# A change to a kernel

A Trainium2 kernel in Tile. Each change is traced through the code before it is run; then its result is given, and at the end why.

## The reference

~~~python
import jax, jax.numpy as jnp
from jax import lax
import numpy as np
D_MODEL = 1024
BATCH = 1
SEQ = 2048
DEPTH = 1
MIX_W = D_MODEL
POOL_W = MIX_W // 2
POOL_GROUPS = 4
POOL_GC = POOL_W // POOL_GROUPS
POOL_WINDOWS = (2, 4, 8, 16)
RWKV_C = MIX_W - POOL_W
HEAD_N = 64
N_HEAD = RWKV_C // HEAD_N
DECAY_LORA = 64
ICLR_LORA = 64
GATE_LORA = 128
SHIFT_COLS = 3 * RWKV_C + DECAY_LORA + ICLR_LORA + GATE_LORA
IN_COLS = POOL_W + SHIFT_COLS
D_FF = ((8 * D_MODEL // 3 + 255) // 256) * 256
RMS_EPS = 1e-6
GN_EPS = 64e-5
kernel_name = "hybrid_pool_rwkv7_adaln_block"
def _rmsnorm(x, g):
    xf = x.astype(jnp.float32)
    y = xf * lax.rsqrt(jnp.mean(xf * xf, axis=-1, keepdims=True) + RMS_EPS)
    return (y * g.astype(jnp.float32)).astype(x.dtype)
def _modulate(h, shift, scale):
    return h * (1.0 + scale[:, None, :]) + shift[:, None, :]
def _token_shift(z):
    return jnp.pad(z, ((0, 0), (1, 0), (0, 0)))[:, :-1]
def _pool_mixer(u, pool_w, pool_scale):
    B, T, _ = u.shape
    uf = u.astype(jnp.float32).reshape(B, T, POOL_GROUPS, POOL_GC)
    cs = jnp.cumsum(uf, axis=1)
    t = jnp.arange(T)
    pooled = []
    for gi, w in enumerate(POOL_WINDOWS):
        csg = cs[:, :, gi]
        prev = jnp.pad(csg, ((0, 0), (w, 0), (0, 0)))[:, :T]
        cnt = jnp.minimum(t + 1, w).astype(jnp.float32)[None, :, None]
        pooled.append((csg - prev) / cnt)
    d = (jnp.stack(pooled, axis=2) - uf).astype(u.dtype)
    y = jnp.einsum('btgc,gcd->btgd', d, pool_w).reshape(B, T, POOL_W)
    return y * pool_scale
def _rwkv7_step(S, inp):
    r, w, k, v, a_vec, b_vec = inp
    sa = jnp.einsum('bhij,bhj->bhi', S, a_vec)
    S = S * w[:, :, None, :] + sa[..., None] * b_vec[:, :, None, :] + v[..., None] * k[:, :, None, :]
    y = jnp.einsum('bhij,bhj->bhi', S, r)
    return S, y
def _rwkv7_mixer(z, w0, w_decay_up, a0, w_iclr_up, w_gate_up, k_k, k_a, r_k, lnx_w, lnx_b):
    B, T, _ = z.shape
    f32 = jnp.float32
    cuts = np.cumsum([RWKV_C, RWKV_C, RWKV_C, DECAY_LORA, ICLR_LORA])
    r, k, v, xw, xa, xg = jnp.split(z, [int(i) for i in cuts], axis=-1)
    w_log = -jax.nn.softplus(-(w0 + jnp.tanh(xw) @ w_decay_up)) - 0.5
    decay = jnp.exp(-jnp.exp(w_log.astype(f32)))
    a = jax.nn.sigmoid(a0 + xa @ w_iclr_up)
    g = jax.nn.sigmoid(xg) @ w_gate_up
    heads = lambda t_: t_.astype(f32).reshape(B, T, N_HEAD, HEAD_N)
    kk = heads(k * k_k)
    kk = kk / jnp.maximum(jnp.sqrt(jnp.sum(kk * kk, axis=-1, keepdims=True)), 1e-12)
    k = k * (1.0 + (a - 1.0) * k_a)
    rh, kh, vh, wh, ah = heads(r), heads(k), heads(v), heads(decay), heads(a)
    tm = lambda t_: jnp.moveaxis(t_, 1, 0)
    S0 = jnp.zeros((B, N_HEAD, HEAD_N, HEAD_N), f32)
    _, y = lax.scan(_rwkv7_step, S0, (tm(rh), tm(wh), tm(kh), tm(vh), tm(-kk), tm(kk * ah)))
    y = jnp.moveaxis(y, 0, 1)
    mu = jnp.mean(y, axis=-1, keepdims=True)
    var = jnp.mean(jnp.square(y - mu), axis=-1, keepdims=True)
    yn = ((y - mu) * lax.rsqrt(var + GN_EPS)).reshape(B, T, RWKV_C) * lnx_w + lnx_b
    bonus = jnp.sum(rh * kh * r_k.astype(f32).reshape(N_HEAD, HEAD_N), axis=-1, keepdims=True) * vh
    out = (yn + bonus.reshape(B, T, RWKV_C)) * g
    return out.astype(z.dtype)
def setup_inputs(seed: int = 0) -> dict:
    key = jax.random.key(seed)
    ks = iter(jax.random.split(key, 32))
    f32 = jnp.float32
    nrm = lambda shape, s: jax.random.normal(next(ks), shape, f32) * s
    uni = lambda shape, lo, hi: jax.random.uniform(next(ks), shape, f32, lo, hi)
    L, D, C = DEPTH, D_MODEL, RWKV_C
    return {
        "x": nrm((BATCH, SEQ, D), 1.0),
        "c": nrm((BATCH, D), 1.0),
        "ada_w": nrm((L, D, 6 * D), D ** -0.5),
        "ada_b": nrm((L, 6 * D), 0.02),
        "norm1_g": 1.0 + nrm((L, D), 0.02),
        "w_in": nrm((L, D, IN_COLS), D ** -0.5),
        "mu_shift": uni((L, SHIFT_COLS), 0.05, 0.95),
        "pool_w": nrm((L, POOL_GROUPS, POOL_GC, POOL_GC), POOL_GC ** -0.5),
        "pool_scale": 1.0 + nrm((L, POOL_W), 0.1),
        "w0": uni((L, C), -6.0, -1.0),
        "w_decay_up": nrm((L, DECAY_LORA, C), 0.5 * DECAY_LORA ** -0.5),
        "a0": nrm((L, C), 0.1),
        "w_iclr_up": nrm((L, ICLR_LORA, C), 0.5 * ICLR_LORA ** -0.5),
        "w_gate_up": nrm((L, GATE_LORA, C), GATE_LORA ** -0.5),
        "k_k": 0.85 + nrm((L, C), 0.02),
        "k_a": 1.0 + nrm((L, C), 0.02),
        "r_k": nrm((L, C), 0.1),
        "lnx_w": 1.0 + nrm((L, C), 0.02),
        "lnx_b": nrm((L, C), 0.02),
        "w_out": nrm((L, MIX_W, D), MIX_W ** -0.5),
        "norm2_g": 1.0 + nrm((L, D), 0.02),
        "w_ffn_gu": nrm((L, D, 2 * D_FF), D ** -0.5),
        "w_ffn_down": nrm((L, D_FF, D), D_FF ** -0.5),
        "final_g": 1.0 + nrm((D,), 0.02),
    }
def reference(x, c, ada_w, ada_b, norm1_g, w_in, mu_shift, pool_w, pool_scale, w0, w_decay_up, a0,
              w_iclr_up, w_gate_up, k_k, k_a, r_k, lnx_w, lnx_b, w_out, norm2_g, w_ffn_gu,
              w_ffn_down, final_g):
    c_act = jax.nn.silu(c)
    for i in range(DEPTH):
        mod = c_act @ ada_w[i] + ada_b[i]
        sh1, sc1, g1, sh2, sc2, g2 = jnp.split(mod, 6, axis=-1)
        h = _modulate(_rmsnorm(x, norm1_g[i]), sh1, sc1)
        z = h @ w_in[i]
        u_pool = z[..., :POOL_W]
        zr = z[..., POOL_W:]
        zr = zr + (_token_shift(zr) - zr) * mu_shift[i]
        y_pool = _pool_mixer(u_pool, pool_w[i], pool_scale[i])
        y_rwkv = _rwkv7_mixer(zr, w0[i], w_decay_up[i], a0[i], w_iclr_up[i], w_gate_up[i],
                              k_k[i], k_a[i], r_k[i], lnx_w[i], lnx_b[i])
        mix = jnp.concatenate([y_pool, y_rwkv], axis=-1) @ w_out[i]
        x = x + g1[:, None, :] * mix
        h2 = _modulate(_rmsnorm(x, norm2_g[i]), sh2, sc2)
        gate, up = jnp.split(h2 @ w_ffn_gu[i], 2, axis=-1)
        x = x + g2[:, None, :] * ((jax.nn.silu(gate) * up) @ w_ffn_down[i])
    return _rmsnorm(x, final_g)
_drawn_inputs = setup_inputs
def setup_inputs(seed=0):
    import zlib
    import numpy as np
    out = dict(_drawn_inputs(seed))
    spreads = {}
    factors = {'norm1_g': 4.846,
     'w_decay_up': 10.176,
     'a0': 5.698,
     'k_a': 3.525,
     'lnx_w': 200.0,
     'lnx_b': 200.0,
     'norm2_g': 20.513,
     'final_g': 24.374,
     'pool_scale': 6.029,
     'k_k': 64.0}
    for name, (base, spread) in spreads.items():
        noise = np.random.default_rng([zlib.crc32(name.encode()), seed]).standard_normal(out[name].shape)
        drawn = base * np.exp(spread * noise) if base else spread * noise
        out[name] = __import__('jax').numpy.asarray(drawn.astype(out[name].dtype))
    for name, factor in factors.items():
        out[name] = (out[name] * factor).astype(out[name].dtype)
    return out
~~~

## The kernel

This version passes the check below. Parts that the changes do not touch are left out, as marked.

~~~python
import math
import concourse.bass as bass
import concourse.tile as tile
from concourse import mybir
F32 = mybir.dt.float32
F32R = mybir.dt.float32r
AF = mybir.ActivationFunctionType
ALU = mybir.AluOpType
PSUM = bass.MemoryType.PSUM
DRAM = bass.MemoryType.DRAM
D = 1024
T = 2048
KT = D // 128
TB = 512
NB = T // TB
CH = 64
NC = TB // CH
FT = 22
NZ = 18
WINS = (2, 4, 8, 16)
DEC = -0.5 * math.exp(-0.5)
COLS = {}
# ... lines 23 to 29 left out
NCOLS = _o
CONSTS = {}
# ... lines 32 to 35 left out
NCONST = _o
OUT_PLAN = (
# ... lines 38 to 43 left out
OUT_ORDER = [o for step in OUT_PLAN for o in step]
def build(tc, io):
    nc = tc.nc
    V, S, G, P, Q = nc.vector, nc.scalar, nc.gpsimd, nc.tensor, nc.sync
    dram = tc.alloc_tile_pool(name="dram", bufs=1, space=DRAM)
    keep = tc.alloc_tile_pool(name="keep", bufs=1)
    wp = tc.alloc_tile_pool(name="wp", bufs=1)
    col = keep.tile([128, NCOLS], F32, name="col")
    Q.dma_start(col, io["cols"])
    cst = keep.tile([128, NCONST], F32, name="cst")
    Q.dma_start(cst, io["consts"])
    def C(n):
        o, w = CONSTS[n]
        return cst[:, o : o + w]
    def K(n, i=None):
        o, w = COLS[n]
        return col[:, o : o + w] if i is None else col[:, o + i : o + i + 1]
    ident = C("id")
    one1 = keep.tile([128, 1], F32, name="one1")
    G.memset(one1, 1.0)
    sums = keep.tile([128, 3, 128], F32R, name="sums")
    raw = wp.tile([128, 8, 128], F32, tag="wraw", bufs=3, name="sums0")
# ... lines 66 to 68 left out
    bd, cmat, ones = (sums[:, i, :] for i in range(3))
    dAR = [dram.tile([NC, 128, 4, 128], F32, name=f"dAR{b}") for b in range(NB)]
    dBH = [dram.tile([NC, 128, 4, 128], F32, name=f"dBH{b}") for b in range(NB)]
    dGM = [dram.tile([NC, 128, 4, 2, 128], F32, name=f"dGM{b}") for b in range(NB)]
    dN = [dram.tile([128, 32, 32], F32, name=f"dN{b}") for b in range(NB)]
    dV = dram.tile([128, 4, 64 + T], F32, name="dV")
    dBV = [dram.tile([128, 4, TB], F32, name=f"dBV{b}") for b in range(NB)]
    dG = [dram.tile([128, 4, TB], F32, name=f"dG{b}") for b in range(NB)]
    dPM = [dram.tile([128, 4, TB], F32, name=f"dPM{b}") for b in range(NB)]
    dX2 = [dram.tile([128, KT, TB], F32, name=f"dX2{b}") for b in range(NB)]
    pcs = keep.tile([128, NB * NC, 4], F32, name="pcs")
    def wload(src, n=8):
        raw = wp.tile([128, 8, 128], F32, tag="wraw", bufs=3, name="wraw")
        Q.dma_start(raw[:, :n, :], src)
        return raw
    def wsplit(raw, n=8):
        hi = wp.tile([128, 8, 128], F32R, tag="whi", bufs=2, name="whi")
        lo = wp.tile([128, 8, 128], F32R, tag="wlo", bufs=2, name="wlo")
        S.copy(hi[:, :n, :], raw[:, :n, :])
        V.tensor_tensor(lo[:, :n, :], raw[:, :n, :], hi[:, :n, :].bitcast(F32), op=ALU.subtract)
        return hi, lo
# ... lines 90 to 107 left out
    def mm3(ps, w, x, start, stop):
        P.matmul(ps, w[0], x[0], start=start, stop=False)
        P.matmul(ps, w[0], x[1], start=False, stop=False)
        P.matmul(ps, w[1], x[0], start=False, stop=stop)
    def mm2(ps, w, x):
        P.matmul(ps, w, x[0], start=True, stop=False)
        P.matmul(ps, w, x[1], start=False, stop=True)
    def parts(pool, tag, src, bufs, n=TB, eng=None):
        hi = pool.tile([128, n], F32R, tag=tag, name="hi", bufs=bufs)
        lo = pool.tile([128, n], F32R, tag=tag, name="lo", bufs=bufs)
        S.copy(hi, src)
        (eng or V).tensor_tensor(lo, src, hi.bitcast(F32), op=ALU.subtract)
        return hi, lo
    eps = keep.tile([128, 2], F32, name="eps")
    G.memset(eps[:, 0:1], 1e-6)
    G.memset(eps[:, 1:2], 64e-5)
    cact = keep.tile([128, 8], F32, name="cact")
    th8 = keep.tile([128, 8], F32, name="th8")
# ... lines 126 to 128 left out
    omm = keep.tile([128, 14], F32, name="omm")
    V.tensor_scalar(omm, K("mu"), -1.0, 1.0, op0=ALU.mult, op1=ALU.add)
    halves = keep.tile([128, 16], F32, name="halves")
# ... lines 132 to 136 left out
    mod = keep.tile([128, 48], F32, name="mod")
    gs = keep.tile([128, 16], F32, name="gs")
    G1, G2 = gs[:, 0:8], gs[:, 8:16]
    def ada_steps(acc, psum, ptag, pbufs, j, tile_of):
        for k in range(KT):
            w = tile_of(k)
            if k == 0:
                V.tensor_scalar(acc, w, cact[:, k : k + 1], None, op0=ALU.mult)
            else:
                V.scalar_tensor_tensor(acc, w, cact[:, k : k + 1], acc, op0=ALU.mult, op1=ALU.add)
            yield
        ps = psum.tile([128, TB], F32, tag=ptag, name="ada", bufs=pbufs)
        for m in range(8):
            P.matmul(ps[:, m : m + 1], acc[:, m * 128 : m * 128 + 128], one1, start=True, stop=True)
        V.tensor_tensor(mod[:, 8 * j : 8 * j + 8], ps[:, 0:8], K("ab")[:, 8 * j : 8 * j + 8], op=ALU.add)
    def rms_scale(pool, psum, ptag, pbufs, xs):
        acc = pool.tile([128, TB], F32, tag="acc", name="acc", bufs=1)
        for k in range(KT):
            if k == 0:
                S.square(acc, xs[k])
            else:
                sq = pool.tile([128, TB], F32, tag="nt", name="sq", bufs=2)
                S.square(sq, xs[k])
                G.tensor_tensor(acc, acc, sq, op=ALU.add)
        ps = psum.tile([128, TB], F32, tag=ptag, name="ms", bufs=pbufs)
        mm2(ps, ones, parts(pool, "hl2", acc, 2))
        rs = pool.tile([128, TB], F32, tag="rs", name="rs", bufs=1)
        S.activation(rs, ps, AF.Ln, bias=eps[:, 0:1], scale=1.0 / D)
        S.activation(rs, rs, AF.Exp, scale=-0.5)
        return rs
    def norm(xs, rs, gain):
        for k in range(KT):
            V.scalar_tensor_tensor(xs[k], xs[k], gain[:, k : k + 1], rs, op0=ALU.mult, op1=ALU.mult)
    def split(xs, shift, hh, hl):
        for k in range(KT):
            sh = shift[:, k : k + 1]
            S.activation(hh[:, k, :], xs[k], AF.Identity, bias=sh)
            V.scalar_tensor_tensor(hl[:, k, :], xs[k], sh, hh[:, k, :].bitcast(F32), op0=ALU.add, op1=ALU.subtract)
    def invert(pool, N):
        W = pool.tile([128, 32, 32], F32, name="W", bufs=1)
        G.memset(W, 0.0)
        G.memset(W.rearrange("p a b -> p (a b)")[:, 0:1024:33], 1.0)
        for t in range(31, 0, -1):
            n = 32 - t
            tmp = pool.tile([128, 256], F32, tag="itmp", name="itmp", bufs=2)
            tv = tmp[:, : t * n].rearrange("p (s c) -> p s c", c=n)
            V.tensor_tensor(
                tv,
                N[:, t, 0:t].unsqueeze(2).to_broadcast([128, t, n]),
                W[:, t, t:32].unsqueeze(1).to_broadcast([128, t, n]),
                op=ALU.mult,
            )
            V.tensor_tensor(W[:, 0:t, t:32], W[:, 0:t, t:32], tv, op=ALU.add)
        return W
    p0 = tc.alloc_tile_pool(name="p0", bufs=1, reuse_waits="tile")
    ps0 = tc.alloc_tile_pool(name="ps0", bufs=1, space=PSUM)
    def load_x(b):
        xs = []
        for k in range(KT):
            xt = p0.tile([128, TB], F32, tag="xt", name="xt", bufs=8)
            Q.dma_start(xt, io["xT"][k, :, b * TB : (b + 1) * TB])
            xs.append(xt)
        return xs
    def ada_first(j, tags):
        acc = p0.tile([128, 1024], F32, tag="W", name="aacc", bufs=1)
        big = []
        for i, tag in enumerate(tags):
            t = p0.tile([128, 4, 1024], F32, tag=tag, name="adaw")
            for k in range(4):
                Q.dma_start(t[:, k, :], io["ada"][j, 4 * i + k].rearrange("p a b -> p (a b)"))
            big.append(t)
        return ada_steps(acc, ps0, "lo", 2, j, lambda k: big[k // 4][:, k % 4, :])
    first = ada_first(1, ("hh", "hl"))
    xs = load_x(0)
    for _ in first:
        pass
    V.scalar_tensor_tensor(G1, mod[:, 8:16], 1.0, K("n1"), op0=ALU.add, op1=ALU.mult)
    first = ada_first(0, ("gm", "hh"))
    rs = rms_scale(p0, ps0, "lo", 2, xs)
    norm(xs, rs, G1)
    for _ in first:
        pass
    def ada_rest():
        for j in (2, 3, 4, 5):
            acc = p0.tile([128, 1024], F32, tag="W", name="aacc", bufs=1)
            yield from ada_steps(acc, ps0, "lo", 2, j, lambda k: wload(io["ada"][j, k]).rearrange("p a b -> p (a b)"))
        V.scalar_tensor_tensor(G2, mod[:, 32:40], 1.0, K("n2"), op0=ALU.add, op1=ALU.mult)
    rest = ada_rest()
    zv = p0.tile([128, 4, 64], F32, tag="tmp", name="zv", bufs=5)
    G.memset(zv, 0.0)
    Q.dma_start(dV[:, :, 0:64], zv)
    lw = wload(io["lora"]).rearrange("p a b -> p (a b)")
    lwh, lwl = parts(p0, "lw", lw, 2, n=1024)
    pw = p0.tile([128, 4, 128], F32, tag="tmp", name="pw", bufs=5)
    Q.dma_start(pw, io["poolw"])
    pwh, pwl = parts(p0, "pw", pw.rearrange("p a b -> p (a b)"), 2)
    carry = [p0.tile([128, 16], F32, name=f"carry{i}") for i in range(2)]
    halo = [p0.tile([128, 4, 16], F32, name=f"halo{i}") for i in range(2)]
    G.memset(carry[0], 0.0)
    G.memset(halo[0], 0.0)
    gmask = C("gm").unsqueeze(1).to_broadcast([128, 4, 128])
    for b in range(NB):
        hh = p0.tile([128, KT, TB], F32R, name="hh")
        hl = p0.tile([128, KT, TB], F32R, name="hl")
        split(xs, mod[:, 0:8], hh, hl)
        def project(ct):
            w = next(stream)
            ps = ps0.tile([128, TB], F32, tag="mm", name="z", bufs=4)
            for k in range(KT):
                mm3(ps, (w[0][:, k, :], w[1][:, k, :]), (hh[:, k, :], hl[:, k, :]), k == 0, k == KT - 1)
            if b >= 2:
                next(rest, None)
            return ps
        def tmp_tile(name):
            return p0.tile([128, TB], F32, tag="tmp", name=name, bufs=5)
        def small_psum(name):
            return ps0.tile([128, TB], F32, tag="lo", name=name, bufs=2)
        def shifted(ct, tag, bufs=1):
            j = ct - 4
            ps = project(ct)
            t1 = tmp_tile("t1")
            S.activation(t1, ps, AF.Copy, scale=omm[:, j : j + 1])
            z = p0.tile([128, TB], F32, tag=tag, name=tag, bufs=bufs)
            prev, new = carry[b % 2], carry[(b + 1) % 2]
            V.scalar_tensor_tensor(z[:, 1:TB], ps[:, 0 : TB - 1], K("mu", j), t1[:, 1:TB], op0=ALU.mult, op1=ALU.add)
            V.scalar_tensor_tensor(z[:, 0:1], prev[:, j : j + 1], K("mu", j), t1[:, 0:1], op0=ALU.mult, op1=ALU.add)
            V.tensor_copy(new[:, j : j + 1], ps[:, TB - 1 : TB])
            return z
        ds = []
        def pool_out(g):
            pm = small_psum("pm")
            c0 = slice(g * 128, g * 128 + 128)
            mm3(pm, (pwh[:, c0], pwl[:, c0]), ds[g], True, True)
            yp = tmp_tile("yp")
            S.activation(yp, pm, AF.Copy, scale=K("ps", g))
            Q.dma_start(dPM[b][:, g, :], yp)
        def pool_mixer():
            for g in range(4):
                w = WINS[g]
                ps = project(g)
                ub = p0.tile([128, 16 + TB], F32, name="ub", bufs=2)
                G.tensor_copy(ub[:, 0:16], halo[b % 2][:, g, :])
                S.copy(ub[:, 16:], ps)
                G.tensor_copy(halo[(b + 1) % 2][:, g, :], ub[:, TB : TB + 16])
                cur = ub
                s = 1
                while s < w:
                    nxt = p0.tile([128, 16 + TB], F32, tag="ua", name="ua", bufs=2)
                    lo = 2 * s - 1
                    G.tensor_tensor(nxt[:, lo:], cur[:, lo:], cur[:, lo - s : 16 + TB - s], op=ALU.add)
                    cur, s = nxt, 2 * s
                d = tmp_tile("d")
                V.scalar_tensor_tensor(d, cur[:, 16:], 1.0 / w, ub[:, 16:], op0=ALU.mult, op1=ALU.subtract)
                if b == 0:
                    ic = C("ic")[:, 16 * g : 16 * g + 16]
                    V.tensor_tensor(d[:, 0:16], cur[:, 16:32], ic, op=ALU.mult)
                    V.tensor_tensor(d[:, 0:16], d[:, 0:16], ub[:, 16:32], op=ALU.subtract)
                if g:
                    pool_out(g - 1)
                ds.append(parts(p0, "dp", d, 4))
            pool_out(3)
        if b + 1 < NB:
            pool_mixer()
        xwa = shifted(16, "zv_", 2)
        xg = shifted(17, "zr", 2)
        S.activation(xwa[0:64, :], xwa[0:64, :], AF.Tanh)
        lah, lal = parts(p0, "la", xwa, 2)
        S.activation(xg, xg, AF.Tanh, scale=0.5)
        V.tensor_scalar(xg, xg, 0.5, 0.5, op0=ALU.mult, op1=ALU.add)
        lgh, lgl = parts(p0, "lg", xg, 2)
        if b + 1 < NB:
            xs = load_x(b + 1)
            rs = rms_scale(p0, ps0, "lo", 2, xs)
            norm(xs, rs, G1)
        N = p0.tile([128, 32, 32], F32, name="N")
        for ct in range(4):
# ... lines 313 to 317 left out
            c1 = slice(512 + ct * 128, 512 + ct * 128 + 128)
            pd = small_psum("pd")
            mm3(pd, (lwh[0:64, c0], lwl[0:64, c0]), (lah[0:64, :], lal[0:64, :]), True, True)
            thd = p0.tile([128, TB], F32, tag="tm2", name="thd", bufs=4)
            S.activation(thd, pd, AF.Tanh, bias=w0h[:, ct : ct + 1], scale=0.5)
            pa = small_psum("pa")
            mm3(pa, (lwh[64:128, c0], lwl[64:128, c0]), (lah[64:128, :], lal[64:128, :]), True, True)
            tha = p0.tile([128, TB], F32, tag="tm2", name="tha", bufs=4)
            S.activation(tha, pa, AF.Tanh, bias=a0h[:, ct : ct + 1], scale=0.5)
            pg = small_psum("pg")
            mm3(pg, (lwh[:, c1], lwl[:, c1]), (lgh, lgl), True, True)
            gt = tmp_tile("gt")
            S.copy(gt, pg)
            Q.dma_start(dG[b][:, ct, :], gt)
            sq = tmp_tile("sqk")
            S.activation(sq, zk, AF.Square, scale=K("kk", ct))
            pn = small_psum("pn")
            mm2(pn, bd, parts(p0, "hl2", sq, 2, eng=G))
            rn = p0.tile([128, TB], F32, tag="tm2", name="rn", bufs=4)
            V.tensor_scalar(rn, pn, 1e-24, None, op0=ALU.max)
# ... lines 338 to 340 left out
            cum = p0.tile([128, TB], F32, tag="tm2", name="cum", bufs=4)
            V.tensor_tensor_scan(cum, C("sm"), thd, 0.0, op0=ALU.mult, op1=ALU.add)
            cum3 = cum.rearrange("p (c t) -> p c t", t=CH)
            pp = p0.tile([128, NC, CH + 1], F32, name="pp")
            G.memset(pp[:, :, 0:1], 1.0)
            S.activation(pp[:, :, 1 : CH + 1], cum3, AF.Exp, scale=DEC)
            pi = p0.tile([128, NC, CH], F32, name="pi")
            S.activation(pi, cum3, AF.Exp, scale=-DEC)
            G.tensor_copy(pcs[:, b * NC : (b + 1) * NC, ct : ct + 1], pp[:, :, CH : CH + 1])
            kn = p0.tile([128, TB], F32, name="kn")
            V.scalar_tensor_tensor(kn, zk, K("kk", ct), rn, op0=ALU.mult, op1=ALU.mult)
            kn3 = kn.rearrange("p (c t) -> p c t", t=CH)
            ar = p0.tile([128, NC, 2, CH], F32, tag="ar", name="ar")
            bk = p0.tile([128, NC, 2, CH], F32, tag="bk", name="bk")
# ... lines 355 to 358 left out
            q = p0.tile([128, TB], F32, name="q")
# ... lines 360 to 365 left out
            bh = p0.tile([128, NC, 128], F32, name="bh")
            G.tensor_tensor(bh, bk2, pp[:, :, CH : CH + 1].to_broadcast([128, NC, 128]), op=ALU.mult)
            Q.dma_start(dBH[b][:, :, ct, :].rearrange("c p t -> p c t"), bh)
            V.scalar_tensor_tensor(q, zr, K("rk", ct), q, op0=ALU.mult, op1=ALU.mult)
            pb = small_psum("pb")
            mm2(pb, bd, parts(p0, "hl2", q, 2, eng=G))
            bv = tmp_tile("bv")
            V.tensor_tensor(bv, pb, zvv, op=ALU.mult)
            Q.dma_start(dBV[b][:, ct, :], bv)
            if ct % 2 == 0:
                gm = p0.tile([128, 2, NC, 2, 128], F32, name="gm")
            for hf in range(2):
                for par in range(2):
                    ps = ps0.tile([128, 4, 128], F32, tag="gr", name="gr", bufs=2)
                    r = slice(64 * par, 64 * par + 64)
                    for c in range(4):
                        P.matmul(ps[:, c, :], bk2[r, 4 * hf + c, :], ar2[r, 4 * hf + c, :], start=True, stop=True)
                    V.tensor_tensor(gm[:, ct % 2, 4 * hf : 4 * hf + 4, par, :], ps, gmask, op=ALU.mult)
            Q.dma_start(
                dGM[b][:, :, ct].rearrange("c p a t -> p c (a t)"), gm[:, ct % 2].rearrange("p c a t -> p c (a t)")
            )
            if ct % 2 == 1:
                g5 = gm.rearrange("p x c a t -> p (x c a) t")
                for bi in range(2):
                    q0 = 64 * bi + 32 * (ct // 2)
                    r = slice(32 * bi, 32 * bi + 32)
                    V.transpose(N[q0 : q0 + 32, :, :], g5[r, :, r].rearrange("p u t -> p t u"))
        if b + 1 == NB:
            pool_mixer()
        if b == 0:
            Q.dma_start(dN[0], invert(p0, N))
        else:
            Q.dma_start(dN[b], N)
    for _ in rest:
        pass
    ps0.release()
    p0.release()
    p1 = tc.alloc_tile_pool(name="p1", bufs=2, reuse_waits="tile")
    ps1 = tc.alloc_tile_pool(name="ps1", bufs=1, space=PSUM, reuse_waits="tile")
    Sb = [p1.tile([128, 4, 128], F32, name=f"Sb{i}", bufs=1) for i in range(2)]
    G.memset(Sb[0], 0.0)
    G.memset(Sb[1], 0.0)
    MT = [p1.tile([64, 4, NC, 2, 64], F32, name=f"MT{i}", bufs=1) for i in range(2)]
    for m in MT:
        G.memset(m[32:64].rearrange("p a c h t -> p (a c h) t")[:, :, 0:32], 0.0)
    def diagonals(b):
        N = p1.tile([128, 32, 32], F32, name="N1", bufs=1)
        Q.dma_start(N, dN[b])
        W = invert(p1, N) if b else N
        mt = MT[b % 2]
        mu = mt.rearrange("p a c h t -> p (a c h) t")
        m11 = p1.tile([32, 4, NC, 2, 32], F32, name="m11", bufs=1)
        mm = m11.rearrange("p a c h t -> p (a c h) t")
        for g in range(2):
            us = slice(32 * g, 32 * g + 32)
            for bi in range(2):
                q0 = 64 * bi + 32 * g
                r = slice(32 * bi, 32 * bi + 32)
                V.transpose(mu[r, us, r].rearrange("p u c -> p c u"), W[q0 : q0 + 32].rearrange("p s c -> p c s"))
            V.transpose(mm[:, us, :].rearrange("p u j -> p j u"), W[32 * g : 32 * g + 32])
        return mt, m11
    def chunk(b, c, mt, m11, yh, yl):
        cc = b * NC + c
        sb, sn = Sb[cc % 2], Sb[(cc + 1) % 2]
        g = p1.tile([128, 8, 128], F32, tag="cg", name="cg", bufs=3)
        Q.dma_start(g, dGM[b][c].rearrange("p x a t -> p (x a) t"))
        a = p1.tile([128, 4, 128], F32, tag="car", name="car")
        Q.dma_start(a, dAR[b][c])
        bh = p1.tile([128, 4, 128], F32, tag="cbh", name="cbh")
        Q.dma_start(bh, dBH[b][c])
        v = p1.tile([128, 4, 128], F32, tag="cv", name="cv")
        Q.dma_start(v, dV[:, :, cc * CH : cc * CH + 128])
        qs = p1.tile([64, 8, 32], F32, tag="qs", name="qs")
        ps = ps1.tile([128, 8, 32], F32, tag="gr", name="pq", bufs=1)
# ... lines 440 to 442 left out
        ps = ps1.tile([128, 8, 32], F32, tag="gr", name="pq2", bufs=1)
# ... lines 444 to 446 left out
        uv = p1.tile([128, 8, 64], F32, tag="uv", name="uv")
        ps = ps1.tile([128, 4, 128], F32, tag="tr", name="trv")
# ... lines 449 to 451 left out
        bt = p1.tile([128, 8, 64], F32, tag="bt", name="bt")
        ps = ps1.tile([128, 4, 128], F32, tag="tr", name="trb")
# ... lines 454 to 456 left out
        pss = p1.tile([128, 4, 64], F32, tag="pss", name="pss")
# ... lines 458 to 460 left out
        px = ps1.tile([64, 8, 64], F32, tag="px", name="px")
# ... lines 462 to 468 left out
        xx = p1.tile([64, 8, 64], F32, tag="xx", name="xx")
        S.copy(xx, px)
        pu = ps1.tile([128, 8, 64], F32, tag="us", name="pu")
# ... lines 472 to 474 left out
        pn = ps1.tile([128, 4, 64], F32, tag="us", name="pn")
# ... lines 476 to 481 left out
        py = ps1.tile([128, 4, 64], F32, tag="py", name="py")
# ... lines 483 to 487 left out
        t = slice(c % 4 * CH, c % 4 * CH + CH)
        S.copy(yh[:, :, t], py)
        V.tensor_tensor(yl[:, :, t], py, yh[:, :, t].bitcast(F32), op=ALU.subtract)
    HB = TB // 2
    HB = TB // 2
    def into(hi, lo, t):
        S.copy(hi, t)
        V.tensor_tensor(lo, t, hi.bitcast(F32), op=ALU.subtract)
    def mixer_norm(b, hf, yh, yl, mh, ml):
        cols = slice(hf * HB, hf * HB + HB)
        def t1(name):
            return p1.tile([128, HB], F32, tag="t1", name=name, bufs=8)
        for ct in range(4):
            bv = t1("bv1")
            Q.dma_start(bv, dBV[b][:, ct, cols])
            gg = t1("gg")
            Q.dma_start(gg, dG[b][:, ct, cols])
            pc = ps1.tile([128, HB], F32, tag="gn", name="pc", bufs=1)
            mm2(pc, cmat, (yh[:, ct, :], yl[:, ct, :]))
            ce = t1("ce")
            S.copy(ce, pc)
            sq = t1("sq1")
            S.square(sq, pc)
            pv = ps1.tile([128, HB], F32, tag="gn", name="pv", bufs=1)
            mm2(pv, bd, parts(p1, "hl2", sq, 4, n=HB))
            S.activation(sq, pv, AF.Ln, bias=eps[:, 1:2], scale=1.0 / 64)
            S.activation(sq, sq, AF.Exp, scale=-0.5)
            V.tensor_tensor(ce, ce, sq, op=ALU.mult)
            V.tensor_scalar(ce, ce, K("lw", ct), K("lb", ct), op0=ALU.mult, op1=ALU.add)
            V.tensor_tensor(ce, ce, bv, op=ALU.add)
            V.tensor_tensor(ce, ce, gg, op=ALU.mult)
            into(mh[:, ct, cols], ml[:, ct, cols], ce)
    rwkv_part = {}
    def out_proj(part, lo, hi):
        b, lo, hi = lo // TB, lo % TB, (hi - 1) % TB + 1
        if part:
            mh, ml = rwkv_part[b]
        else:
            mh = p1.tile([128, 4, TB], F32R, tag="mph", name="mph", bufs=1)
            ml = p1.tile([128, 4, TB], F32R, tag="mpl", name="mpl", bufs=1)
            for g in range(4):
                t = p1.tile([128, TB], F32, tag="xr", name="pm", bufs=4)
                Q.dma_start(t, dPM[b][:, g, :])
                into(mh[:, g, :], ml[:, g, :], t)
        for m in range(KT):
            w = next(stream)
            xr = p1.tile([128, TB], F32, tag="xr", name="xr", bufs=4)
            Q.dma_start(xr[:, lo:hi], dX2[b][:, m, lo:hi] if part else io["xT"][m, :, b * TB + lo : b * TB + hi])
            ps = ps1.tile([128, TB], F32, tag="mm", name="po", bufs=2)
            for k in range(4):
                mm3(ps[:, lo:hi], (w[0][:, k, :], w[1][:, k, :]), (mh[:, k, lo:hi], ml[:, k, lo:hi]), k == 0, k == 3)
            V.scalar_tensor_tensor(
                xr[:, lo:hi], ps[:, lo:hi], mod[:, 16 + m : 17 + m], xr[:, lo:hi], op0=ALU.mult, op1=ALU.add
            )
            Q.dma_start(dX2[b][:, m, lo:hi], xr[:, lo:hi])
    nxt = diagonals(0)
    for b in range(NB):
        inv = nxt
        for hf in range(2):
            yh = p1.tile([128, 4, HB], F32R, tag="yh", name="yh", bufs=3)
            yl = p1.tile([128, 4, HB], F32R, tag="yl", name="yl", bufs=3)
            for c in range(4 * hf, 4 * hf + 4):
                chunk(b, c, *inv, yh, yl)
            if hf == 0:
                mh = p1.tile([128, 4, TB], F32R, tag="mh", name="mh", bufs=1)
                ml = p1.tile([128, 4, TB], F32R, tag="ml", name="ml", bufs=1)
                rwkv_part[b] = mh, ml
                if b:
                    out_proj(*OUT_PLAN[b][0])
            mixer_norm(b, hf, yh, yl, mh, ml)
        if b + 1 < NB:
            nxt = diagonals(b + 1)
        for o in OUT_PLAN[b][1 if b else 0 :]:
            out_proj(*o)
    for o in OUT_PLAN[NB]:
        out_proj(*o)
    ps1.release()
    p1.release()
    p2 = tc.alloc_tile_pool(name="p2", bufs=2, reuse_waits="tile")
    ps2 = tc.alloc_tile_pool(name="ps2", bufs=1, space=PSUM, reuse_waits="tile")
    def load_x2(b):
        xs = []
        for k in range(KT):
            t = p2.tile([128, TB], F32, tag="x2t", name="x2t", bufs=8)
            Q.dma_start(t, dX2[b][:, k, :])
            xs.append(t)
        rs = rms_scale(p2, ps2, "ms", 2, xs)
        norm(xs, rs, G2)
        return xs
    xs = load_x2(0)
    for b in range(NB):
        h2h = p2.tile([128, KT, TB], F32R, tag="h2h", name="h2h", bufs=1)
        h2l = p2.tile([128, KT, TB], F32R, tag="h2l", name="h2l", bufs=1)
        split(xs, mod[:, 24:32], h2h, h2l)
        ah = p2.tile([128, FT, TB], F32R, tag="ah", name="ah", bufs=1)
        al = p2.tile([128, FT, TB], F32R, tag="al", name="al", bufs=1)
        for f in range(FT):
            pp = []
            for half in range(2):
                w = next(stream)
                ps = ps2.tile([128, TB], F32, tag="gu", name="gu", bufs=4)
                for k in range(KT):
                    mm3(ps, (w[0][:, k, :], w[1][:, k, :]), (h2h[:, k, :], h2l[:, k, :]), k == 0, k == KT - 1)
                pp.append(ps)
            th = p2.tile([128, TB], F32, tag="th", name="th")
            S.activation(th, pp[0], AF.Tanh, scale=0.5)
            V.scalar_tensor_tensor(th, th, 1.0, pp[0], op0=ALU.add, op1=ALU.mult)
            V.scalar_tensor_tensor(th, th, 0.5, pp[1], op0=ALU.mult, op1=ALU.mult)
            S.copy(ah[:, f, :], th)
            V.tensor_tensor(al[:, f, :], th, ah[:, f, :].bitcast(F32), op=ALU.subtract)
        if b + 1 < NB:
            xs = load_x2(b + 1)
        x3 = []
        for m in range(KT):
            ps = ps2.tile([128, TB], F32, tag="dn", name="dn", bufs=2)
            for f0 in range(0, FT, 8):
                n = min(8, FT - f0)
                w = next(stream)
                for i in range(n):
                    f = f0 + i
                    mm3(ps, (w[0][:, i, :], w[1][:, i, :]), (ah[:, f, :], al[:, f, :]), f == 0, f == FT - 1)
            xr = p2.tile([128, TB], F32, tag="xr2", name="xr2")
            Q.dma_start(xr, dX2[b][:, m, :])
            o = p2.tile([128, TB], F32, tag="x3", name="x3", bufs=8)
            V.scalar_tensor_tensor(o, ps, mod[:, 40 + m : 41 + m], xr, op0=ALU.mult, op1=ALU.add)
            x3.append(o)
        rs = rms_scale(p2, ps2, "ms", 2, x3)
        for m in range(KT):
            S.activation(x3[m], x3[m], AF.Copy, scale=K("fg", m))
            (G if m % 3 == 2 else V).tensor_tensor(x3[m], x3[m], rs, op=ALU.mult)
            Q.dma_start(io["outT"][m, :, b * TB : (b + 1) * TB], x3[m])
    ps2.release()
    p2.release()
    wp.release()
    keep.release()
    dram.release()
def layouts(i):
    import numpy as np
    f = np.float32
    def cols(a, n):
        return np.asarray(a, f).reshape(n, 128).T
    w_in = np.asarray(i["w_in"], f)[0].reshape(KT, 128, NZ, 128).transpose(2, 1, 0, 3)
    w_gu = np.asarray(i["w_ffn_gu"], f)[0].reshape(KT, 128, 2 * FT, 128).transpose(2, 1, 0, 3)
    w_out = np.asarray(i["w_out"], f)[0].reshape(KT, 128, KT, 128).transpose(2, 1, 0, 3)
    w_dn = np.asarray(i["w_ffn_down"], f)[0].reshape(FT, 128, KT, 128).transpose(2, 1, 0, 3)
    ada = np.asarray(i["ada_w"], f)[0].reshape(KT, 128, 6, 8, 128).transpose(2, 0, 1, 3, 4)
    lora = np.concatenate(
        [
# ... lines 636 to 639 left out
    )
    parts = [
        ("c", i["c"]), ("n1", i["norm1_g"]), ("n2", i["norm2_g"]), ("fg", i["final_g"]), ("ab", i["ada_b"]),
        ("mu", i["mu_shift"]), ("ps", i["pool_scale"]), ("w0", i["w0"]), ("a0", i["a0"]), ("kk", i["k_k"]),
        ("ka", i["k_a"]), ("rk", i["r_k"]), ("lw", i["lnx_w"]), ("lb", i["lnx_b"]),
    ]
    allcols = np.concatenate([cols(a, COLS[n][1]) for n, a in parts], axis=1)
    s = np.arange(128)
    t = np.arange(128)
# ... lines 649 to 657 left out
    )
    return {
        "xT": np.asarray(i["x"], f)[0].T.reshape(KT, 128, T),
        "ada": ada, "cols": allcols, "consts": consts, "sums": np.stack([blk, eye - blk / f(64)], axis=1),
         "w_in": w_in, "w_out": w_out, "w_gu": w_gu, "w_dn": w_dn,
        "lora": lora.reshape(128, 8, 128), "poolw": np.asarray(i["pool_w"], f)[0].transpose(1, 0, 2),
    }
def kernel(**inputs):
    import numpy as np
    import concourse.bacc as bacc
    from concourse.bass_utils import run_bass_kernel_spmd
    arrays = {k: np.ascontiguousarray(v, dtype=np.float32) for k, v in layouts(inputs).items()}
    nc = bacc.Bacc("TRN2", target_bir_lowering=False, num_devices=1)
    io = {k: nc.dram_tensor(k, a.shape, F32, kind="ExternalInput").ap() for k, a in arrays.items()}
    io["outT"] = nc.dram_tensor("outT", (KT, 128, T), F32, kind="ExternalOutput").ap()
    with tile.TileContext(nc, schedule_with_timeline_sim=True) as tc:
        build(tc, io)
    r = run_bass_kernel_spmd(nc, [arrays], core_ids=[0])
    return np.ascontiguousarray(np.asarray(r.results[0]["outT"]).reshape(D, T).T).reshape(1, T, D)
~~~

## The check

Each version is built for the chip and then run in the instruction-level simulator with its race detector on. The run must end, and the outputs must be finite and agree with the reference within bounds. A version can fail by a data race, a semaphore race, a deadlock, NaN or inf, wrong values, a read of memory that it has not written, or a refusal by the build. The simulator fills memory that was never written with NaN and refuses most reads of bytes that still belong to an earlier tile. Tile gives a tile its slot at its first write; tiles of one tag take their slots in the order in which the code first writes them, while other ready work may be reordered; a deadlock over slots is found when the kernel is built. The race detector takes semaphore waits and drains, with what follows from them, as order. Queue order serves between TensorE's matmuls and transposes, except in the row-tile case below; on another engine it does not order a compute instruction's write after an earlier compute instruction's read, whatever the distance. It also counts as data races, when nothing orders them, two engines on one PSUM bank and 32-partition quadrant, reads included; two matmuls from different row tiles of one tiling mode into one bank and quadrant; and two Pool instructions in which different Q7 cores both read or both write the same 16 partitions, the cores being counted from each operand's start partition. A wait on an engine's compute instruction covers its earlier compute instructions. Most reads of SBUF or PSUM bytes last written under another tensor's name are refused, padding included.

## Change 1, to the kernel above

~~~diff
--- before.py
+++ after.py
@@ -189,7 +189,10 @@
             V.tensor_tensor(W[:, 0:t, t:32], W[:, 0:t, t:32], tv, op=ALU.add)
         return W
     p0 = tc.alloc_tile_pool(name="p0", bufs=1, reuse_waits="tile")
+    r0 = tc.alloc_tile_pool(name="r0", bufs=1, side="right", reuse_waits="tile")
     ps0 = tc.alloc_tile_pool(name="ps0", bufs=1, space=PSUM)
+    psr = tc.alloc_tile_pool(name="psr", bufs=1, side="right", space=PSUM)
+    turn = [0]
     def load_x(b):
         xs = []
         for k in range(KT):
@@ -201,7 +204,7 @@
         acc = p0.tile([128, 1024], F32, tag="W", name="aacc", bufs=1)
         big = []
         for i, tag in enumerate(tags):
-            t = p0.tile([128, 4, 1024], F32, tag=tag, name="adaw")
+            t = (p0 if tag == "gm" else r0).tile([128, 4, 1024], F32, tag=tag, name="adaw")
             for k in range(4):
                 Q.dma_start(t[:, k, :], io["ada"][j, 4 * i + k].rearrange("p a b -> p (a b)"))
             big.append(t)
@@ -222,33 +225,35 @@
             yield from ada_steps(acc, ps0, "lo", 2, j, lambda k: wload(io["ada"][j, k]).rearrange("p a b -> p (a b)"))
         V.scalar_tensor_tensor(G2, mod[:, 32:40], 1.0, K("n2"), op0=ALU.add, op1=ALU.mult)
     rest = ada_rest()
-    zv = p0.tile([128, 4, 64], F32, tag="tmp", name="zv", bufs=5)
+    zv = p0.tile([128, 4, 64], F32, tag="tmp", name="zv", bufs=4)
     G.memset(zv, 0.0)
     Q.dma_start(dV[:, :, 0:64], zv)
     lw = wload(io["lora"]).rearrange("p a b -> p (a b)")
     lwh, lwl = parts(p0, "lw", lw, 2, n=1024)
-    pw = p0.tile([128, 4, 128], F32, tag="tmp", name="pw", bufs=5)
+    pw = r0.tile([128, 4, 128], F32, tag="d", name="pw", bufs=3)
     Q.dma_start(pw, io["poolw"])
-    pwh, pwl = parts(p0, "pw", pw.rearrange("p a b -> p (a b)"), 2)
+    pwh, pwl = parts(r0, "pw", pw.rearrange("p a b -> p (a b)"), 2)
     carry = [p0.tile([128, 16], F32, name=f"carry{i}") for i in range(2)]
-    halo = [p0.tile([128, 4, 16], F32, name=f"halo{i}") for i in range(2)]
+    halo = [r0.tile([128, 4, 16], F32, name=f"halo{i}") for i in range(2)]
     G.memset(carry[0], 0.0)
     G.memset(halo[0], 0.0)
     gmask = C("gm").unsqueeze(1).to_broadcast([128, 4, 128])
     for b in range(NB):
-        hh = p0.tile([128, KT, TB], F32R, name="hh")
-        hl = p0.tile([128, KT, TB], F32R, name="hl")
+        hh = r0.tile([128, KT, TB], F32R, name="hh")
+        hl = r0.tile([128, KT, TB], F32R, name="hl")
         split(xs, mod[:, 0:8], hh, hl)
-        def project(ct):
+        def project(ct, b=b):
             w = next(stream)
-            ps = ps0.tile([128, TB], F32, tag="mm", name="z", bufs=4)
+            turn[0] += 1
+            pool, tag = (psr, "mm") if ct < 4 or turn[0] % 2 else (ps0, "z")
+            ps = pool.tile([128, TB], F32, tag=tag, name="z", bufs=2)
             for k in range(KT):
                 mm3(ps, (w[0][:, k, :], w[1][:, k, :]), (hh[:, k, :], hl[:, k, :]), k == 0, k == KT - 1)
             if b >= 2:
                 next(rest, None)
             return ps
         def tmp_tile(name):
-            return p0.tile([128, TB], F32, tag="tmp", name=name, bufs=5)
+            return p0.tile([128, TB], F32, tag="tmp", name=name, bufs=4)
         def small_psum(name):
             return ps0.tile([128, TB], F32, tag="lo", name=name, bufs=2)
         def shifted(ct, tag, bufs=1):
@@ -263,29 +268,29 @@
             V.tensor_copy(new[:, j : j + 1], ps[:, TB - 1 : TB])
             return z
         ds = []
-        def pool_out(g):
-            pm = small_psum("pm")
+        def pool_out(g, b=b):
+            pm = psr.tile([128, TB], F32, tag="mm", name="pm", bufs=2)
             c0 = slice(g * 128, g * 128 + 128)
             mm3(pm, (pwh[:, c0], pwl[:, c0]), ds[g], True, True)
-            yp = tmp_tile("yp")
+            yp = r0.tile([128, TB], F32, tag="d", name="yp", bufs=3)
             S.activation(yp, pm, AF.Copy, scale=K("ps", g))
             Q.dma_start(dPM[b][:, g, :], yp)
-        def pool_mixer():
+        def pool_mixer(b=b):
             for g in range(4):
                 w = WINS[g]
                 ps = project(g)
-                ub = p0.tile([128, 16 + TB], F32, name="ub", bufs=2)
+                ub = r0.tile([128, 16 + TB], F32, name="ub", bufs=2)
                 G.tensor_copy(ub[:, 0:16], halo[b % 2][:, g, :])
                 S.copy(ub[:, 16:], ps)
                 G.tensor_copy(halo[(b + 1) % 2][:, g, :], ub[:, TB : TB + 16])
                 cur = ub
                 s = 1
                 while s < w:
-                    nxt = p0.tile([128, 16 + TB], F32, tag="ua", name="ua", bufs=2)
+                    nxt = r0.tile([128, 16 + TB], F32, tag="ua", name="ua", bufs=2)
                     lo = 2 * s - 1
                     G.tensor_tensor(nxt[:, lo:], cur[:, lo:], cur[:, lo - s : 16 + TB - s], op=ALU.add)
                     cur, s = nxt, 2 * s
-                d = tmp_tile("d")
+                d = r0.tile([128, TB], F32, tag="d", name="d", bufs=3)
                 V.scalar_tensor_tensor(d, cur[:, 16:], 1.0 / w, ub[:, 16:], op0=ALU.mult, op1=ALU.subtract)
                 if b == 0:
                     ic = C("ic")[:, 16 * g : 16 * g + 16]
@@ -293,10 +298,12 @@
                     V.tensor_tensor(d[:, 0:16], d[:, 0:16], ub[:, 16:32], op=ALU.subtract)
                 if g:
                     pool_out(g - 1)
-                ds.append(parts(p0, "dp", d, 4))
+                ds.append(parts(r0, "dp", d, 2))
             pool_out(3)
         if b + 1 < NB:
             pool_mixer()
+        else:
+            last_pool_mixer = pool_mixer
         xwa = shifted(16, "zv_", 2)
         xg = shifted(17, "zr", 2)
         S.activation(xwa[0:64, :], xwa[0:64, :], AF.Tanh)
@@ -390,8 +397,6 @@
                     q0 = 64 * bi + 32 * (ct // 2)
                     r = slice(32 * bi, 32 * bi + 32)
                     V.transpose(N[q0 : q0 + 32, :, :], g5[r, :, r].rearrange("p u t -> p t u"))
-        if b + 1 == NB:
-            pool_mixer()
         if b == 0:
             Q.dma_start(dN[0], invert(p0, N))
         else:
@@ -402,6 +407,7 @@
     p0.release()
     p1 = tc.alloc_tile_pool(name="p1", bufs=2, reuse_waits="tile")
     ps1 = tc.alloc_tile_pool(name="ps1", bufs=1, space=PSUM, reuse_waits="tile")
+    box = {}
     Sb = [p1.tile([128, 4, 128], F32, name=f"Sb{i}", bufs=1) for i in range(2)]
     G.memset(Sb[0], 0.0)
     G.memset(Sb[1], 0.0)
@@ -496,7 +502,7 @@
     def mixer_norm(b, hf, yh, yl, mh, ml):
         cols = slice(hf * HB, hf * HB + HB)
         def t1(name):
-            return p1.tile([128, HB], F32, tag="t1", name=name, bufs=8)
+            return box["q"].tile([128, HB], F32, tag="t1", name=name, bufs=8)
         for ct in range(4):
             bv = t1("bv1")
             Q.dma_start(bv, dBV[b][:, ct, cols])
@@ -509,7 +515,7 @@
             sq = t1("sq1")
             S.square(sq, pc)
             pv = ps1.tile([128, HB], F32, tag="gn", name="pv", bufs=1)
-            mm2(pv, bd, parts(p1, "hl2", sq, 4, n=HB))
+            mm2(pv, bd, parts(box["q"], "hl2", sq, 4, n=HB))
             S.activation(sq, pv, AF.Ln, bias=eps[:, 1:2], scale=1.0 / 64)
             S.activation(sq, sq, AF.Exp, scale=-0.5)
             V.tensor_tensor(ce, ce, sq, op=ALU.mult)
@@ -523,17 +529,17 @@
         if part:
             mh, ml = rwkv_part[b]
         else:
-            mh = p1.tile([128, 4, TB], F32R, tag="mph", name="mph", bufs=1)
-            ml = p1.tile([128, 4, TB], F32R, tag="mpl", name="mpl", bufs=1)
+            mh = box["q"].tile([128, 4, TB], F32R, tag="mph", name="mph", bufs=1)
+            ml = box["q"].tile([128, 4, TB], F32R, tag="mpl", name="mpl", bufs=1)
             for g in range(4):
-                t = p1.tile([128, TB], F32, tag="xr", name="pm", bufs=4)
+                t = box["q"].tile([128, TB], F32, tag="xr", name="pm", bufs=4)
                 Q.dma_start(t, dPM[b][:, g, :])
                 into(mh[:, g, :], ml[:, g, :], t)
         for m in range(KT):
             w = next(stream)
-            xr = p1.tile([128, TB], F32, tag="xr", name="xr", bufs=4)
+            xr = box["q"].tile([128, TB], F32, tag="xr", name="xr", bufs=4)
             Q.dma_start(xr[:, lo:hi], dX2[b][:, m, lo:hi] if part else io["xT"][m, :, b * TB + lo : b * TB + hi])
-            ps = ps1.tile([128, TB], F32, tag="mm", name="po", bufs=2)
+            ps = psr.tile([128, TB], F32, tag="mm", name="po", bufs=2)
             for k in range(4):
                 mm3(ps[:, lo:hi], (w[0][:, k, :], w[1][:, k, :]), (mh[:, k, lo:hi], ml[:, k, lo:hi]), k == 0, k == 3)
             V.scalar_tensor_tensor(
@@ -544,23 +550,25 @@
     for b in range(NB):
         inv = nxt
         for hf in range(2):
-            yh = p1.tile([128, 4, HB], F32R, tag="yh", name="yh", bufs=3)
-            yl = p1.tile([128, 4, HB], F32R, tag="yl", name="yl", bufs=3)
+            yh = p1.tile([128, 4, HB], F32R, tag="yh", name="yh")
+            yl = p1.tile([128, 4, HB], F32R, tag="yl", name="yl")
             for c in range(4 * hf, 4 * hf + 4):
                 chunk(b, c, *inv, yh, yl)
+            if b == 0 and hf == 0:
+                last_pool_mixer()
+                r0.release()
+                r1 = box["q"] = tc.alloc_tile_pool(name="r1", bufs=1, side="right", reuse_waits="tile")
             if hf == 0:
-                mh = p1.tile([128, 4, TB], F32R, tag="mh", name="mh", bufs=1)
-                ml = p1.tile([128, 4, TB], F32R, tag="ml", name="ml", bufs=1)
+                mh = r1.tile([128, 4, TB], F32R, tag="mh", name="mh", bufs=1)
+                ml = r1.tile([128, 4, TB], F32R, tag="ml", name="ml", bufs=1)
                 rwkv_part[b] = mh, ml
                 if b:
                     out_proj(*OUT_PLAN[b][0])
             mixer_norm(b, hf, yh, yl, mh, ml)
         if b + 1 < NB:
             nxt = diagonals(b + 1)
-        for o in OUT_PLAN[b][1 if b else 0 :]:
-            out_proj(*o)
-    for o in OUT_PLAN[NB]:
-        out_proj(*o)
+            for o in OUT_PLAN[b][1 if b else 0 :]:
+                out_proj(*o)
     ps1.release()
     p1.release()
     p2 = tc.alloc_tile_pool(name="p2", bufs=2, reuse_waits="tile")
@@ -575,12 +583,16 @@
         norm(xs, rs, G2)
         return xs
     xs = load_x2(0)
+    for o in OUT_PLAN[NB - 1][1:] + OUT_PLAN[NB]:
+        out_proj(*o)
+    r1.release()
+    r2 = tc.alloc_tile_pool(name="r2", bufs=1, side="right", reuse_waits="tile")
     for b in range(NB):
         h2h = p2.tile([128, KT, TB], F32R, tag="h2h", name="h2h", bufs=1)
         h2l = p2.tile([128, KT, TB], F32R, tag="h2l", name="h2l", bufs=1)
         split(xs, mod[:, 24:32], h2h, h2l)
-        ah = p2.tile([128, FT, TB], F32R, tag="ah", name="ah", bufs=1)
-        al = p2.tile([128, FT, TB], F32R, tag="al", name="al", bufs=1)
+        ah = r2.tile([128, FT, TB], F32R, tag="ah", name="ah", bufs=1)
+        al = r2.tile([128, FT, TB], F32R, tag="al", name="al", bufs=1)
         for f in range(FT):
             pp = []
             for half in range(2):
@@ -589,7 +601,7 @@
                 for k in range(KT):
                     mm3(ps, (w[0][:, k, :], w[1][:, k, :]), (h2h[:, k, :], h2l[:, k, :]), k == 0, k == KT - 1)
                 pp.append(ps)
-            th = p2.tile([128, TB], F32, tag="th", name="th")
+            th = r2.tile([128, TB], F32, tag="th", name="th", bufs=2)
             S.activation(th, pp[0], AF.Tanh, scale=0.5)
             V.scalar_tensor_tensor(th, th, 1.0, pp[0], op0=ALU.add, op1=ALU.mult)
             V.scalar_tensor_tensor(th, th, 0.5, pp[1], op0=ALU.mult, op1=ALU.mult)
@@ -599,16 +611,16 @@
             xs = load_x2(b + 1)
         x3 = []
         for m in range(KT):
-            ps = ps2.tile([128, TB], F32, tag="dn", name="dn", bufs=2)
+            ps = psr.tile([128, TB], F32, tag="mm", name="dn", bufs=2)
             for f0 in range(0, FT, 8):
                 n = min(8, FT - f0)
                 w = next(stream)
                 for i in range(n):
                     f = f0 + i
                     mm3(ps, (w[0][:, i, :], w[1][:, i, :]), (ah[:, f, :], al[:, f, :]), f == 0, f == FT - 1)
-            xr = p2.tile([128, TB], F32, tag="xr2", name="xr2")
+            xr = r2.tile([128, TB], F32, tag="xr2", name="xr2", bufs=2)
             Q.dma_start(xr, dX2[b][:, m, :])
-            o = p2.tile([128, TB], F32, tag="x3", name="x3", bufs=8)
+            o = r2.tile([128, TB], F32, tag="x3", name="x3", bufs=8)
             V.scalar_tensor_tensor(o, ps, mod[:, 40 + m : 41 + m], xr, op0=ALU.mult, op1=ALU.add)
             x3.append(o)
         rs = rms_scale(p2, ps2, "ms", 2, x3)
@@ -617,6 +629,8 @@
             (G if m % 3 == 2 else V).tensor_tensor(x3[m], x3[m], rs, op=ALU.mult)
             Q.dma_start(io["outT"][m, :, b * TB : (b + 1) * TB], x3[m])
     ps2.release()
+    psr.release()
+    r2.release()
     p2.release()
     wp.release()
     keep.release()
~~~

### Trace

1. The hunks in order.
 - Pools `r0` (SBUF, right) and `psr` (PSUM, right) are added, with `turn`.
 - `ada_first` places tags hh and hl in `r0`, and gm in `p0`.
 - Tag tmp goes from 5 to 4 slots. `pw`, `halo`, `hh`, `hl`, `ub`, `ua` and `dp` move to `r0`. A new tag "d" has 3 slots.
 - `project` picks psr/"mm" or ps0/"z", 2 slots each. `pm` moves to psr/"mm". `dp` goes from 4 to 2 slots.
 - The last block's `pool_mixer` runs after chunks 0 to 3 of the second phase, then `r0` gives way to `r1`.
 - `mixer_norm`, `out_proj`, `mh` and `ml` use `r1`. `po` and `dn` use psr/"mm". `yh` and `yl` go from 3 to 2 slots.
 - The last `out_proj` calls follow `load_x2(0)`. `r2` takes `ah`, `al`, `th`, `xr2` and `x3`.

2. PSUM banks; each tile here takes one 2 KiB bank.
 - First phase: psr mm 2 + z 2 + lo 2 + gr 2 = 8.
 - Second phase: gr, tr, px, us, py and gn at one each give 6, plus psr 2 = 8.
 - Third phase: gu 4 + ms 2 + psr 2 = 8.
 Every phase uses exactly the eight banks.

3. SBUF in the first phase: does the sum grow? tmp loses 2048 bytes, "d" adds 3·2048 = 6144, and dp loses 2·2048 = 4096. The net is 0 bytes; everything else only moves between `p0` and `r0` at equal size. The passing total, part of it in omitted lines, is kept to the byte.

4. SBUF in the later phases.
 - `p1` without the moved tags is about 110 KiB from its printed tiles (MT 32, cg 12, m11 8, yh and yl 16, the rest smaller). The printed part of `p0` is already near 114 KiB.
 - `r0` is hh 16 + hl 16 + pw 4 + d 6 + dp 4 + ub and ua 8.25 + halo 0.5, about 55 KiB. So `p1` beside `r0` needs no more than the first phase.
 - `r1` is t1 8, hl2 4, mph and mpl 16, xr 8, mh and ml 16 = 52 KiB, below `r0`.
 - Third phase: `p2` is x2t 16, h2h 16, h2l 16, acc 2, nt 4, hl2 4, rs 2 = 60. `r2` is ah 44, al 44, th 4, xr2 4, x3 16 = 112. The 172 KiB is the old single pool with the same slot counts.
 - `p2` beside `r1` is 112 KiB.

5. Do two dp slots hold a pair too few? `parts` takes hi and lo, so there is one pair. For g=1 the code runs `pool_out(g - 1)`, whose matmuls read `ds[0]`, and only then `ds.append(parts(r0, "dp", d, 2))`. The new hi waits for matmuls issued before it. For g=3 the same holds, and `pool_out(3)` reads the last pair. Nothing reads `ds[0]` after that, so one pair is enough.

6. Tag "d" with three slots: `pw` dies after `pwh, pwl`. For g=1, `d` is written, then `yp` of g=0, then `parts` reads `d`. Two are live, so neither waits on the other.

7. Tag tmp with four slots: the printed users `t1`, `gt`, `sqk`, `bv` and `zv` each end at a reader a line or two later, and `d` and `yp` have left the tag. Users in the omitted lines of the ct loop cannot be counted. No printed line holds five.

8. psr/"mm" rotation. Block 0 has ct 0 to 3, all psr. In each g, `ps` is read by `S.copy(ub[:, 16:], ps)` before `pm` of g−1 is written, and `pm` is read by the activation at once. For ct ≥ 4, `turn[0] % 2` alternates the pools; `shifted` finishes with each `ps` before the next call. At most two live tiles share a tag. `po` and `dn` also have a reader right after the last matmul.

9. The delayed `last_pool_mixer`: which names does it see?
 - `b` in the second phase becomes 0, but `pool_mixer(b=b)`, `project(ct, b=b)` and `pool_out(g, b=b)` fix 3 at definition.
 - `hh`, `hl` and `ds` are closed over; block 3 binds them last and no later line rebinds them. Inside, `nxt`, `cur`, `d` and `ps` are local, so `nxt = diagonals(0)` does not collide.
 - Could it touch the released `ps0`? With ct 0 to 3 the test `ct < 4` takes psr, and `pm` is psr. `p0` is not named: ub, ua, d, yp and dp are `r0`.
 - The halo read is `halo[1]`, written by block 2's `halo[(2 + 1) % 2]`.

10. `next(rest, None)` with b=3 in the delayed call: `rest` has 4·8 = 32 yields. Block 2 gives 18 steps and block 3 now 14 before the call, so 32. `for _ in rest` then runs only the final ada matmuls and G2, with `ps0` still open. The delayed calls find it exhausted. Before the change the 33rd step did the same work, so the order of `wload` calls made by `rest` against projections is unchanged.

11. Weight order: the `stream` body is left out, so its order must match consumption as before. Old: block 3's ct 16, 17 and heads, then 0 to 3, then the output plan. New: chunks consume no weights, `if b:` blocks `out_proj` at b=0, hf=0, so 0 to 3 still come first. The plan then runs 0, 1, 2, 3[0], and after `load_x2(0)` 3[1:] and 4. `load_x2` takes no weight. The sequence is the same.

12. `load_x2(0)` now precedes some `out_proj` calls: is dX2[0] complete? OUT_PLAN's entries are omitted. But `mh` has one slot, and block 1's `mixer_norm` writes it first; `out_proj(*OUT_PLAN[1][0])`, which comes before that write, is likely the last place where block 0's `mh` is read. So part 1 of block 0 is likely issued by then, and it reads dX2[0] as left by part 0. Tile orders the DMA reads after those writes. The `+` needs both plan entries of one sequence type; that line is not printed.

13. The late `out_proj` calls use `box["q"]`, `psr`, `mod` and `rwkv_part[3]`, all alive until `r1.release()`. Nothing from `p1` is named. `r1` is set before the first `mixer_norm` and before `mh` at b=0, so no name is unset.

14. Two slots for yh: hf=0's pair is read by `mixer_norm` before hf=1's following pair needs it. The third yh waits on the first's matmuls, issued earlier, which closes the cycle question.

15. Reuse of space: `r1` lies on `r0`, whose last users are block 3's pool matmuls and dPM DMAs, traced earlier. `r2` at 112 KiB reaches below `r1` into bytes once held by `p1`. Both are released before `r2` opens and carry `reuse_waits="tile"`. `r0` is released while `p1` and `psr` are open; it is the only right-hand SBUF pool, and `psr` is PSUM. At the end `r2` and `psr` are each alone on their side.

16. Operands: GpSimd still touches only SBUF (`ub`, `ua`, `halo`). The psr readers are ScalarE and VectorE. The Trainium skill bars GpSimd and DMA from PSUM, and no moved line breaks that.

17. Weighing: no fault was found. The riskiest new access is the delayed read of `hh`/`hl` and the psr banks after `p0` and `ps0` are gone; `ct < 4` and the default `b=b` close it. Remaining doubt lies in the builder's two-sided pools and the tmp users in omitted lines. The forecast is a pass.

Verdict before the run: it passes the check (chance of passing: 82 in 100).

### Result

The version passed the check.

## Why change 1 passed

A near version produced NaN or inf:

~~~text
NonfiniteError: dPM3_102 has 65536 nan elements, 100%
~~~

From that version to this one:

~~~diff
--- before.py
+++ after.py
@@ -243,5 +243,5 @@
         hl = r0.tile([128, KT, TB], F32R, name="hl")
         split(xs, mod[:, 0:8], hh, hl)
-        def project(ct):
+        def project(ct, b=b):
             w = next(stream)
             turn[0] += 1
@@ -269,5 +269,5 @@
             return z
         ds = []
-        def pool_out(g):
+        def pool_out(g, b=b):
             pm = psr.tile([128, TB], F32, tag="mm", name="pm", bufs=2)
             c0 = slice(g * 128, g * 128 + 128)
@@ -276,5 +276,5 @@
             S.activation(yp, pm, AF.Copy, scale=K("ps", g))
             Q.dma_start(dPM[b][:, g, :], yp)
-        def pool_mixer():
+        def pool_mixer(b=b):
             for g in range(4):
                 w = WINS[g]
~~~

The place most easily broken is the pool mixer of block 3, now called from the second phase, where the shared loop variable `b` is 0. The deciding rule is Python's closure rule, seen in the code: a free variable is read when the function runs, while a default is fixed at `def`. `def pool_out(g, b=b):` and `def pool_mixer(b=b):` therefore keep 3.

The near version lacks those defaults, so `b` is 0 inside the delayed call. `Q.dma_start(dPM[b][:, g, :], yp)` then sends block 3's pooled output into `dPM[0]`, and nothing ever writes `dPM[3]`. The message names `dPM3_102` with 65536 NaN elements, which is 128·512: one group slice, likely the one fetched by `Q.dma_start(t, dPM[b][:, g, :])` in `out_proj`. The simulator fills unwritten memory with NaN.

Beyond the message: `pool_mixer` with 0 would also take `halo[0]` instead of `halo[1]`, apply the `if b == 0` correction, and overwrite block 0's pooled output before its plan reads it.

In the kernel before the change, the call stood inside the first loop, where `b` still was 3.

On a chip. No chip run of this version is shown, and a pass in the simulator leaves that open.

The trace in hindsight. Step 9 decided it: it notes that `b` becomes 0 in the second phase and that the defaults fix 3, and it checks `halo[1]` against block 2's write. Step 17 names the same delayed call as the riskiest, but for its reads of `hh`/`hl` and its psr banks. The near version confirms that the call is fragile, though it broke at a write, and the trace did not spell out the unwritten `dPM[3]`.

Recounted: eight banks per phase, 54.75 KiB for `r0`, 52 for `r1`, 112 for `r2`, 32 yields.

Steps 7, 8, 10, 11 and 12 lean partly on left-out lines: the ct loop, the stream and OUT_PLAN. The pass settles for the check the doubts about two-sided pools, four tmp slots and the `+` of plan entries.

To carry over. When a nested function is stored and called after its loop has ended, check every free variable against its value at the call, above all a loop name that a later loop reuses, and check that each indexed DRAM tile still gets its writer.
